# A change to a kernel

A Trainium2 kernel in Tile. Each change is traced through the code before it is run; then its result is given, and at the end why.

## The inputs

From the reference program:

~~~python
D_MODEL = 1024
BATCH = 1
SEQ = 512
DEPTH = 1
CTX_LEN = 256
GRID_W = 64
RET_W = D_MODEL // 2
RET_HEADS = 4
RET_HEAD_DIM = RET_W // RET_HEADS
FOURIER_W = D_MODEL - RET_W
FOURIER_GROUPS = 4
FOURIER_GROUP_DIM = FOURIER_W // FOURIER_GROUPS
MIX_W = RET_W + FOURIER_W
IN_W = 4 * RET_W + FOURIER_W
D_FF = ((8 * D_MODEL // 3 + 127) // 128) * 128
CONV_WIDTH = 3
CHUNK = 128
ROPE_BASE = 10000.0
NORM_EPS = 1e-6
N_MOD = 6
CONV_WIDTH_2 = D_MODEL // 2
CONV_KERNEL = 31
N_HEADS = 8
HEAD_DIM = 64
ATT_WIDTH = N_HEADS * HEAD_DIM
N_BRANCH = 2
D_FF_2 = -(-8 * D_MODEL // (3 * 256)) * 256
IN_COLS = 2 * CONV_WIDTH_2 + 3 * ATT_WIDTH + N_BRANCH * D_MODEL
Q_BLOCK = 128
EPS = 1e-6
_drawn_inputs = setup_inputs
def setup_inputs(seed=0):
    out = dict(first_inputs(seed))
    for name, value in second_inputs(seed + 1).items():
        if name != "x":
            out[name + "_2"] = value
    return out
def setup_inputs(seed=0):
    import zlib
    import numpy as np
    out = dict(_drawn_inputs(seed))
    spreads = {}
    factors = {'conv_b': 5.012,
     'pre_mix_g_2': 5.974,
     'post_mix_g_2': 6.766,
     'pre_ffn_g_2': 16.84,
     'post_ffn_g_2': 29.122,
     'conv_b_2': 8.0,
     'conv_ln_g_2': 29.369,
     'conv_ln_b_2': 28.141}
    for name, (base, spread) in spreads.items():
        noise = np.random.default_rng([zlib.crc32(name.encode()), seed]).standard_normal(out[name].shape)
        drawn = base * np.exp(spread * noise) if base else spread * noise
        out[name] = __import__('jax').numpy.asarray(drawn.astype(out[name].dtype))
    for name, factor in factors.items():
        out[name] = (out[name] * factor).astype(out[name].dtype)
    return out
~~~

## The kernel

This version passes the check below. Parts that the changes do not touch are left out, as marked.

~~~python
import math
import numpy as np
import concourse.bass as bass
import concourse.tile as tile
from concourse import mybir
F32 = mybir.dt.float32
F32R = mybir.dt.float32r
BF16 = mybir.dt.bfloat16
AF = mybir.ActivationFunctionType
ALU = mybir.AluOpType
AX = mybir.AxisListType
P = 128
SEQ, D, CTX = 512, 1024, 256
D_FF = 2816
CK = 31
# ... lines 16 to 22 stand in the diff
PRE = 0
SLOTS = {3: 2, 4: 2, 5: 2, 6: 2, 7: 2, 8: 2}
AH = (1, 0, 2)
FINE = 2
SEGS = (4, 4, 4, 4, 6)
AFTER = (1, 1, 1, 1, 5)
WAIT = (3, 3, 3, 3)
EXTRA = lambda full: {[n for n, e in enumerate(full) if e[3] == k][3] for k in ('out','wo')}
ADA_A, ADA_B = 6, 3
def constants():
    f = np.float32
    c = {}
    c["ident"] = np.eye(P, dtype=f)
    i = np.arange(P)
    lower = (i[:, None] >= i[None, :]).astype(f)
    c["tri"] = np.concatenate([-lower, lower], axis=1)
    m, q = i[:, None], i[None, :]
    c["dpos"] = np.concatenate(
        [np.maximum(q - m, 0), np.maximum(m - q, 0), np.broadcast_to(q + 1, (P, P)), np.broadcast_to(P - q, (P, P))],
        axis=1,
    ).astype(f)
    c["ppos"] = np.stack([127 - i, i, 255 - i, 127 - i, i, 128 + i, 0 * i + 128, 0 * i], axis=1).astype(f)
    t = np.arange(SEQ)
    freqs = (f(10000.0) ** (-np.arange(32, dtype=f) / f(32))).astype(f)
    ang = np.concatenate(
        [(t // 64).astype(f)[:, None] * freqs, (t % 64).astype(f)[:, None] * freqs], axis=1
    ).astype(f)
    cos, sin = np.cos(ang).astype(f), np.sin(ang).astype(f)
    c["rope"] = np.ascontiguousarray(np.concatenate([cos, sin], axis=1))
    tt = t.astype(np.int64)
    kc, ks = np.arange(257), np.arange(1, 256)
    angc = 2 * np.pi * ((tt[:, None] * kc[None]) % SEQ) / SEQ
    angs = 2 * np.pi * ((tt[:, None] * ks[None]) % SEQ) / SEQ
    c["dft_l"] = (np.concatenate([np.cos(angc), np.sin(angs)], axis=1) / np.sqrt(SEQ)).astype(f)
    ae = 2 * np.pi * ((i[:, None] * i[None]) % P) / P
    c["dft_d"] = (np.concatenate([np.cos(ae), np.sin(ae)], axis=1) / np.sqrt(P)).astype(f)
    return c
class Kernel:
    def __init__(self, nc, tc, d, sb, cpool, psp, dram):
# ... lines 62 to 69 stand in the diff
    def ps(self, shape=(P, 512)):
        return self.psp.tile(list(shape), F32, tag="ps", name=self.nm("ps"))
    def t2(self, shape=(P, 512), dt=F32):
        return self.sb.tile(list(shape), dt, tag="t2", bufs=8, name=self.nm("t2"))
    def s8(self, shape, dt=F32):
        return self.sb.tile(list(shape), dt, tag="s8", bufs=10, name=self.nm("s8"))
    def sm(self, shape, dt=F32):
        return self.sb.tile(list(shape), dt, tag="sm", bufs=8, name=self.nm("sm"))
# ... lines 78 to 81 left out
        return self.cp.tile(list(shape), dt, tag=n, name=n, bufs=1)
    def mm3(self, out, lh, ll, rh, rl, start, stop):
        mm = self.nc.tensor.matmul
        mm(out, lh, rh, start=start, stop=False)
        mm(out, ll, rh, start=False, stop=False)
        mm(out, lh, rl, start=False, stop=stop)
# ... lines 88 to 97 stand in the diff
        if wait == 0:
            self._advance(item)
        return item
    def _advance(self, item):
        while item[0] <= 0:
# ... lines 103 to 105 left out
            else:
                w = next(item[1], None)
            if w is None:
                item[0] = None
                self.live.remove(item)
# ... lines 111 to 121 stand in the diff
                self._advance(item)
    def finish(self, *items):
        while any(i[0] is not None for i in items):
            self.tick()
    def flush_background(self):
        for steps in (self.bg, self.bg2):
            while steps:
                steps.pop(0)()
    def dense(self, out, parts):
        n, cost = len(parts), 0
        for i, (lh, ll, rh, rl) in enumerate(parts):
            self.mm3(out, lh, ll, rh, rl, i == 0, i == n - 1)
            cost += out.shape[-1]
            if cost >= 2048:
                cost = 0
                self.tick()
    def set_stream(self, order, ahead=2):
        self.order, self.ready, self.pos, self.done, self.ahead = order, {}, 0, 0, ahead
    def _emit(self, i):
        nc = self.nc
        kind, src, shape, extra = self.order[i]
        raw = self.sb.tile([P, 2048], F32, tag="raw", bufs=2, name=self.nm("raw"))
        rv = raw.rearrange("p (a b) -> p a b", a=shape[0])
        if kind == "w2":
            rv = raw.rearrange("p (a t b) -> p a t b", a=shape[0], t=2)
            for t in range(2):
                nc.sync.dma_start(out=rv[:, :, t, :], in_=src[t])
        else:
            nc.sync.dma_start(out=rv, in_=src)
        if kind == "ada":
            extra(raw)
            return
        if i in self.extra:
            hi, lo = self.s8([P, 2048], F32R), self.s8([P, 2048], F32R)
        else:
            hi = self.sb.tile([P, 2048], F32R, tag="wh", bufs=3, name=self.nm("wh"))
            lo = self.sb.tile([P, 2048], F32R, tag="wl", bufs=3, name=self.nm("wl"))
# ... lines 159 to 165 stand in the diff
            lo.rearrange("p (a b) -> p a b", a=a),
        )
    def chunk(self, key, ahead=None):
        while self.order[self.pos][0] == "ada":
            if self.done <= self.pos:
                self._emit(self.pos)
                self.done = self.pos + 1
            self.pos += 1
        i = self.pos
        assert self.order[i][3] == key, (self.order[i][3], key)
        self.pos += 1
        self.prefetch(self.ahead if ahead is None else ahead)
        return self.ready.pop(i)
    def prefetch(self, want):
        j = i = self.pos - 1
        while j < len(self.order):
# ... lines 182 to 185 left out
            if j >= self.done:
                self._emit(j)
                self.done = j + 1
            j += 1
    def ada_block(self, w, b, sv, col, kind, dst, mul_):
        nc = self.nc
        st = {}
        def step(raw, c):
            r = raw.rearrange("p (j f) -> p j f", j=2)
            if c == 0:
                st["acc"] = self.sb.tile([P, 1024], F32, tag="adaacc", bufs=1, name=self.nm("adaacc"))
                nc.gpsimd.memset(st["acc"], 0.0)
                nc.gpsimd.dma_start(out=st["acc"][0:1, :], in_=b[:, col : col + 1024])
                st["dst"] = dst()
                st["mul"] = mul_() if kind == "G" else None
                if kind == "G":
                    nc.gpsimd.dma_start(out=st["dst"], in_=st["mul"][0].partition_broadcast(P))
            acc = st["acc"]
            for jj in range(2):
                j = 2 * c + jj
                nc.vector.scalar_tensor_tensor(acc, r[:, jj], sv[:, j : j + 1], acc, op0=ALU.mult, op1=ALU.add)
            if c < 3:
                return
# ... lines 209 to 220 stand in the diff
                    nc.tensor.matmul(pg, self.ones, lo, start=False, stop=True)
# ... lines 222 to 238 stand in the diff
            for c in range(4)
        ]
    def square(self, src, ss, i, n):
        nc = self.nc
        junk = self.sb.tile([P, 512], BF16, tag="junk", bufs=1, name=self.nm("junk"))
        nc.scalar.activation(junk[:, : src.shape[-1]], src, AF.Square, accum_out=ss[:, 1 + i : 2 + i])
# ... lines 245 to 249 left out
    def power(self, ss):
        r = self.sm([P, 1])
        self.nc.gpsimd.tensor_tensor(r, ss[:, 0:1], self.mhalf, op=ALU.pow)
        return r
    def rstd(self, srcs, n):
        ss = self.sm([P, 4])
        for i, s in enumerate(srcs):
            self.square(s, ss, i, n)
        return self.power(ss)
    def post_norm(self, yG, ss, xt):
        r = self.power(ss)
        for hf in range(2):
            sl = slice(hf * 512, hf * 512 + 512)
            self.nc.vector.scalar_tensor_tensor(xt[:, sl], yG[hf], r, xt[:, sl], op0=ALU.mult, op1=ALU.add)
    def pre_norm(self, xt, tt, A, B, hh, hl, wait):
# ... lines 265 to 267 left out
        for hf in range(2):
            xn = self.t2()
            nc.vector.tensor_scalar(xn, xt[:, hf * 512 : hf * 512 + 512], r, None, op0=ALU.mult)
            xns.append(xn)
        yield wait
        for hf in range(2):
            xn = xns[hf]
            ps = self.ps()
            for q in range(4):
                nc.tensor.transpose(ps[:, q * P : q * P + P], xn[:, q * P : q * P + P], self.ident)
            h = xn
            for q in range(4):
                k = hf * 4 + q
                sl = slice(q * P, q * P + P)
                if hf == 0:
                    nc.scalar.activation(h[:, sl], ps[:, sl], AF.Identity, scale=A[:, k : k + 1], bias=B[:, k : k + 1])
                else:
                    nc.vector.tensor_scalar(
                        h[:, sl], ps[:, sl], A[:, k : k + 1], B[:, k : k + 1], op0=ALU.mult, op1=ALU.add
                    )
            hv = h.rearrange("p (k t) -> p k t", k=4)
            ks = slice(hf * 4, hf * 4 + 4)
            ts = slice(tt * P, tt * P + P)
            self.split(hv, hh[:, ks, ts], hl[:, ks, ts], eng="act")
    def load_x(self, src):
        self.x = [self.s8([P, 2, D]) for _ in range(2)]
        for i in range(2):
            self.nc.gpsimd.dma_start(
                out=self.x[i], in_=src[i * 256 : i * 256 + 256, :].rearrange("(t p) c -> p t c", p=P))
    def xt(self, tt):
        return self.x[tt // 2][:, tt % 2, :]
    def new_h(self):
        self.hh = self.sb.tile([P, 8, 512], F32R, tag="hh", bufs=1, name=self.nm("hh"))
        self.hl = self.sb.tile([P, 8, 512], F32R, tag="hl", bufs=1, name=self.nm("hl"))
    def columns(self, parts, eng):
        nc = self.nc
        n = sum(r for _, r, _ in parts)
        rows = self.t2([P, P])
        at = 0
        for name, r, src in parts:
            eng.dma_start(out=rows[at : at + r, :], in_=src)
            at += r
        yield 6
        ps = self.ps()
        nc.tensor.transpose(ps[:, :n], rows[:n, :], self.ident[:n, :n])
        t = self.const([P, n], name="cols")
        nc.vector.tensor_copy(t, ps[:, :n])
        at = 0
        for name, r, _ in parts:
            self.cols[name] = t[:, at : at + r]
            at += r
    def rows_of(self, name, lo=None, hi=None):
# ... lines 320 to 322 left out
        if lo is not None:
            ap = ap[:, lo:hi]
        return ap.rearrange("o (r p) -> (o r) p", p=P)
    def build(self):
        nc, d = self.nc, self.d
        self.cols = {}
        self.ident = self.const([P, P], name="ident")
        x0 = [self.s8([P, 2, D]) for _ in range(2)]
        xc = self.s8([P, 2, D])
# ... lines 332 to 336 left out
        self.onesf = self.const([P, P], name="onesf")
        nc.gpsimd.memset(self.onesf, 1.0)
        self.ones = self.const([P, P], F32R, name="ones")
# ... lines 340 to 347 left out
        def ada_load(k2):
            out = []
            for base in (1024, 0):
                if k2 % 2 == 0:
                    raw = self.s8([P, 8, 256])
                else:
                    raw = self.sb.tile([P, 8, 256], F32, tag="raw", bufs=2, name=self.nm("raw"))
# ... lines 355 to 358 left out
        def ada_mm(k2, raws):
            ps = self.ps()
            for n, raw in enumerate(raws):
# ... lines 362 to 366 left out
                hi = self.sb.tile([P, 8, 256], F32R, tag="wh", bufs=3, name=self.nm("wh"))
                lo = self.sb.tile([P, 8, 256], F32R, tag="wl", bufs=3, name=self.nm("wl"))
# ... lines 369 to 408 left out
        def norm_in(xt, tt, ctx):
            r = self.rstd([xt[:, 0:512], xt[:, 512:1024]], D)
            for hf in range(2):
# ... lines 412 to 416 left out
                pv = ps.rearrange("p (k t) -> p k t", k=4)
                ts = slice(tt * P, tt * P + P)
                dst = xnTc[:, hf * 4 : hf * 4 + 4, ts] if ctx else xnT[hf][:, :, ts]
# ... lines 420 to 423 left out
        for tt in range(2):
# ... lines 425 to 427 left out
        for tt in range(2, 4):
            norm_in(x0[tt // 2][:, tt % 2, :], tt, False)
        self.new_h()
        hh, hl = self.hh, self.hl
# ... lines 432 to 434 left out
        def modulate0(k, ctx):
            h = self.t2([P, 256 if ctx else 512])
            src = xnTc[:, k, :] if ctx else xnT[k // 4][:, k % 4, :]
# ... lines 438 to 443 left out
        def ada_tr(k2, pa):
# ... lines 445 to 452 left out
            ks = slice(2 * k2, 2 * k2 + 2)
# ... lines 454 to 456 left out
            nc.vector.scalar_tensor_tensor(A0[:, ks], A0[:, ks], 1.0, gb, op0=ALU.add, op1=ALU.mult)
            bb = cols["bada"][:, ks].unsqueeze(2).to_broadcast([P, 2, 2])
            nc.vector.tensor_tensor(B0[:, ks], m[:, 2:4], bb, op=ALU.add)
        acc = [None] * 6
        wks = [wk, None]
        def keys(ks, which):
            for k in ks:
                if k == 4 and wks[1] is None:
                    wks[1] = self.chunk("k")
                wh, wl = wks[k // 4]
                for a in which:
                    if acc[a] is None:
                        acc[a] = self.ps()
                    ts = slice((a % 4) * P, (a % 4) * P + P)
                    lh, ll = (hh, hl) if a < 4 else (hch, hcl)
                    self.mm3(acc[a], lh[:, k, ts], ll[:, k, ts], wh[:, k % 4, :], wl[:, k % 4, :], k == 0, k == 7)
        LAT, CT = (0, 1, 2, 3), (4, 5)
        for k2 in range(4):
            ks = (2 * k2, 2 * k2 + 1)
            if k2 == 2:
                self.rows = self.s8([P, 2, 1024])
            pa = pas[k2] if k2 < len(pas) else ada_mm(k2, raws[k2])
            if k2 < 3 and len(raws) == k2 + 1:
                raws.append(ada_load(k2 + 1))
# ... lines 481 to 483 left out
            for k in ks:
# ... lines 485 to 491 left out
            for k in ks:
# ... lines 493 to 496 left out
        self.mixer1(hh, hl, hch, hcl, acc)
# ... lines 498 to 500 left out
    def late_columns(self):
        ro, g = self.rows_of, self.nc.gpsimd
        cwv = ro("conv_w")
        for parts in (
# ... lines 505 to 510 left out
        ):
            self.spawn(self.columns(parts, g))
    def make_stream(self):
        d, vec, cols = self.d, self.vec, self.cols
        def b512(w, k0, c0):
            return w.rearrange("(k p) f -> p k f", p=P)[:, k0 : k0 + 4, c0 : c0 + 512]
# ... lines 517 to 524 left out
        w_in2, w_o2 = d["w_in_2"][0], d["w_o_2"][0]
        wfi, wfo = d["w_ffn_in_2"][0], d["w_ffn_out_2"][0]
        order = []
        def add(kind, src, shape, key):
            order.append((kind, src, shape, key))
        for nm_, c0 in (("k", 512), ("v", 1024), ("f", 2048)):
            for c in range(2):
                add("w", b512(w_in, 4 * c, c0), (4, 512), nm_)
        add("w", d["dft_l"].rearrange("(k p) f -> p k f", p=P), (4, 512), "dft")
        for nm_, c0 in (("q", 0), ("g", 1536)):
            for c in range(2):
                add("w", b512(w_in, 4 * c, c0), (4, 512), nm_)
        for hf in range(2):
            for c in (1, 0):
                add("w", b512(w_out, 4 * c, hf * 512), (4, 512), "out")
        self.segs = []
        i = 0
        for n in SEGS:
            self.segs.append(list(range(i, i + n)))
            i += n
        def ffn_order(wu, wd):
            for s, seg in enumerate(self.segs):
                for j, t in enumerate(seg):
                    add("w2", apair(wu, t * P, D_FF + t * P), (8, 256), "up")
                    if s > 0 and j == self.down_after(s):
                        for t2_ in self.segs[s - 1][::2]:
                            add("w", b1024(wd, t2_), (2, 1024), "down")
            for t2_ in self.segs[-1][::2]:
                add("w", b1024(wd, t2_), (2, 1024), "down")
# ... lines 554 to 565 stand in the diff
                add("w", a256(w_in2, 3584 + j * 256), (8, 256), s_)
            elif s_[:2] == "yc":
                add("w", b512(d["w_conv_out_2"][0], 0, j * 512), (4, 512), s_)
            else:
                add("w", b512(d["w_att_out_2"][0], 0, j * 512), (4, 512), s_)
        for hf in range(2):
            for c in range(2):
                add("w", b512(w_o2, 4 * c, hf * 512), (4, 512), "wo")
# ... lines 574 to 582 left out
        ad += one(4096, "A", const(vec["Af"]), col("gf1")) + one(3072, "B", const(vec["Bf"]), None)
        ad += one(5120, "G", Gf, const(d["g_ffn_post"]))
        ad += two(1024, "A", const(vec["A1"]), col("g12")) + two(0, "B", const(vec["B1"]), None)
        ad += two(4096, "A", const(vec["A2"]), col("g22")) + two(3072, "B", const(vec["B2"]), None)
        ad += two(2048, "G", Ga, const(d["post_mix_g_2"]))
        last = two(5120, "G", Gf, const(d["post_ffn_g_2"]))
        ffn2 = [n for n, e in enumerate(order) if e[3] == "up"][22]
        keys_ = [e[3] for e in order]
        out0, up0, u0 = keys_.index("out"), keys_.index("up"), keys_.index("u")
        slots = dict(SLOTS)
        first, end = up0 + ADA_A, u0 - ADA_B
        for i in range(24):
# ... lines 595 to 601 stand in the diff
            full.append(e)
            for _ in range(slots.get(n, 0)):
                full.append(ad.pop(0))
        self.set_stream(full)
        self.extra = EXTRA(full)
        kk = [e[3] if e[0] != "ada" else None for e in full]
        n2 = [n for n, k in enumerate(kk) if k == "wo"][-1]
# ... lines 609 to 615 stand in the diff
    def mixer1(self, hh, hl, hch, hcl, acc):
        nc, d, cols = self.nc, self.d, self.cols
        dec = self.const([P, 8], name="dec")
        nc.gpsimd.dma_start(out=dec[:, 0:4], in_=d["ret_decay_fwd"][0].partition_broadcast(P))
        nc.gpsimd.dma_start(out=dec[:, 4:8], in_=d["ret_decay_bwd"][0].partition_broadcast(P))
        ppos = self.const([P, 8], name="ppos")
        nc.gpsimd.dma_start(out=ppos, in_=d["ppos"])
        tab = self.s8([P, 4, 512])
# ... lines 624 to 629 left out
        dpos = self.t2()
        nc.gpsimd.dma_start(out=dpos, in_=d["dpos"])
        dd = self.t2([P, 256])
        nc.gpsimd.dma_start(out=dd, in_=d["dft_d"])
        lg = self.const([P, 8], name="lg")
        t = self.sm([P, 8])
# ... lines 636 to 643 left out
        for i, (l, p) in enumerate(((lgf, 0), (lgb, 1), (lgf, 2), (lgf, 3), (lgb, 4), (lgb, 5), (lgf, 6), (lgb, 6))):
# ... lines 645 to 655 left out
        self.split(dd, ddh, ddl)
        hv = lambda ap: ap.rearrange("p (h c) -> p h c", h=4)
        def bc(ap, n):
            return ap.unsqueeze(2).to_broadcast([P, 4, n])
        def apply_rope(dst, ps, tt, scale):
            s = self.t2()
            nc.scalar.activation(s, ps, AF.Copy, scale=scale)
            v = s.rearrange("p (h s c) -> p h s c", h=4, s=2)
            cos = cosT[:, tt, :].unsqueeze(1).unsqueeze(1).to_broadcast([P, 4, 2, 64])
            sn = sinT[:, tt, :].unsqueeze(1).unsqueeze(1).to_broadcast([P, 4, 2, 64])
            m2 = self.t2()
            m2v = m2.rearrange("p (h s c) -> p h s c", h=4, s=2)
            nc.gpsimd.tensor_tensor(m2v, v[:, :, ::-1, :], sn, op=ALU.mult)
            nc.vector.tensor_tensor(dst.rearrange("p (h s c) -> p h s c", h=4, s=2), v, cos, op=ALU.mult)
            dv = dst.rearrange("p (h s c) -> p h s c", h=4, s=2)
            nc.vector.tensor_tensor(dv[:, :, 0], dv[:, :, 0], m2v[:, :, 0], op=ALU.subtract)
            nc.vector.tensor_tensor(dv[:, :, 1], dv[:, :, 1], m2v[:, :, 1], op=ALU.add)
        kk = self.s8([P, 4, 512])
        ckv = self.s8([P, 2, 2, 512])
        for a in range(2):
            nc.scalar.copy(ckv[:, a, 0, :], acc[4 + a])
        for a in range(4):
            apply_rope(kk[:, a, :], acc[a], a, 1.0)
        def proj(w, tt, lh=hh, ll=hl):
            ps = self.ps()
            ts = slice(tt * P, tt * P + P)
            self.dense(ps, [
                (lh[:, k, ts], ll[:, k, ts], w[k // 4][0][:, k % 4, :], w[k // 4][1][:, k % 4, :]) for k in range(8)])
            return ps
        vv = self.s8([P, 4, 512])
        w = [self.chunk("v") for _ in range(2)]
        for tt in range(2):
            nc.scalar.copy(ckv[:, tt, 1, :], proj(w, tt, hch, hcl))
        sf = self.const([P, 4, P], name="sf")
        def context():
            for dr in range(2):
                kws = []
                for a in range(2):
                    kw = self.t2()
                    nc.vector.tensor_tensor(hv(kw), hv(ckv[:, a, 0, :]), bc(wts[:, 2 + 2 * dr + a, :], P), op=ALU.mult)
                    kws.append(kw)
                yield 4
                ps = self.ps()
                for h in range(4):
                    hs = slice(h * P, h * P + P)
                    for a in range(2):
                        nc.tensor.matmul(ps[:, hs], kws[a][:, hs], ckv[:, a, 1, hs], start=(a == 0), stop=(a == 1))
                nc.scalar.copy(sf if dr == 0 else stb[:, 3], hv(ps))
        stb = self.s8([P, 4, 4, P])
        ctx = self.spawn(context())
        for tt in range(4):
            nc.scalar.copy(vv[:, tt, :], proj(w, tt))
        def state(dr, n):
            z = self.t2()
            nc.vector.tensor_tensor(hv(z), hv(kk[:, n, :]), bc(wts[:, dr, :], P), op=ALU.mult)
            yield 1
# ... lines 712 to 728 left out
        for tt in range(4):
# ... lines 730 to 759 left out
        def chunk(n):
# ... lines 761 to 771 left out
            st = state(0, n) if n < 3 else None
# ... lines 773 to 810 left out
            ts = slice(n * P, n * P + P)
# ... lines 812 to 814 left out
        for tt in range(4):
# ... lines 816 to 820 left out
        for tt in range(4):
# ... lines 822 to 826 left out
    def out_proj(self, key, mh, ml, order, G, A, B, needs=()):
# ... lines 828 to 831 left out
        w.append(self.chunk(key, ahead=0))
        self.h_ready = [None] * 4
        for group in ((0, 1), (2, 3)):
            for hf in range(2):
                for tt in group:
# ... lines 837 to 839 left out
                    ts = slice(tt * P, tt * P + P)
# ... lines 841 to 859 left out
    def up(self, ps, w, t, hh, hl, cs=slice(0, 512), nk=8):
        wh, wl = w
        fs = slice(t * P, t * P + P)
        self.dense(ps[:, cs], [(wh[:, k, fs], wl[:, k, fs], hh[:, k, cs], hl[:, k, cs]) for k in range(nk)])
# ... lines 864 to 875 left out
    def ffn(self, blk):
        nc, cols = self.nc, self.cols
        hh, hl = self.hh, self.hl
# ... lines 879 to 893 left out
        def act(pa, pb, t, gh, gl):
# ... lines 895 to 901 left out
            self.split(a, gh, gl)
        def down(s, g):
            seg = self.segs[s]
            w = [self.chunk("down") for _ in seg[::2]]
# ... lines 906 to 908 left out
            for tt in range(4):
                ss, yG = self.ssb([P, 4]), []
                for hf in range(2):
                    ps = self.ps()
                    ts, cs = slice(tt * P, tt * P + P), slice(hf * 512, hf * 512 + 512)
                    self.dense(ps, [
                        (g[i][0][:, ts], g[i][1][:, ts], w[i // 2][0][:, i % 2, cs], w[i // 2][1][:, i % 2, cs])
                        for i in range(len(seg))])
                    yy = y[tt // 2][:, tt % 2, cs]
                    if s == 0:
                        nc.scalar.copy(yy, ps)
                    else:
                        nc.vector.tensor_tensor(yy, ps, yy, op=ALU.add)
                    if last:
                        self.square(yy, ss, hf, D)
                        yG.append(self.t2())
                        (nc.vector if tt == 3 else nc.gpsimd).tensor_tensor(yG[hf], yy, G[:, cs], op=ALU.mult)
                if last:
# ... lines 927 to 929 left out
                    if blk == 1:
                        nc.scalar.dma_start(out=self.xs[tt * P : tt * P + P, :], in_=xt)
                        self.h_ready.append(self.spawn(
                            self.pre_norm(xt, tt, self.vec["A1"], self.vec["B1"], self.hh, self.hl, WAIT[tt]), urgent=URGENT))
# ... lines 934 to 936 left out
        for s, seg in enumerate(self.segs):
            gh, gl = self.s8([P, 4, 512], F32R), self.s8([P, 4, 512], F32R)
            g = [(gh[:, i, :], gl[:, i, :]) for i in range(4)]
            if len(seg) > 4:
                gm = self.s8([P, 4, 512], F32R)
                g += [(gm[:, i, :], gm[:, 2 + i, :]) for i in range(2)]
            if s == 0:
                self.up_first("up", lambda i, pa, pb: act(pa, pb, seg[i], *g[i]))
            for j in range(2 if s == 0 else 0, len(seg)):
                w = self.chunk("up")
                pa, pb = self.ps(), self.ps()
                self.up(pa, w, 0, hh, hl)
                self.up(pb, w, 1, hh, hl)
# ... lines 950 to 957 left out
    def mixer2(self):
        nc, d, cols = self.nc, self.d, self.cols
        hh, hl = self.hh, self.hl
        u = self.s8([P, 4, 512])
        ca = self.s8([P, 4, 512])
        half = self.sb.tile([P, 1024], F32, tag="adaacc", bufs=1, name=self.nm("taps"))
        def conv_steps(j):
            cw = lambda k: cols["cw2"][:, k * 4 + j : k * 4 + j + 1]
            def first():
                if j == 3:
                    nc.scalar.activation(
                        ca[:, j, :], u[:, j, :], AF.Identity, scale=cw(CK - 1), bias=cols["cb2"][:, j : j + 1])
                    return
                nc.vector.tensor_scalar(
                    ca[:, j, :], u[:, j, :], cw(CK - 1), cols["cb2"][:, j : j + 1], op0=ALU.mult, op1=ALU.add)
            def tap(sh):
                w = cw(CK - 1 - sh)
                if j == 3:
                    m = half[:, sh % 2 * 512 : sh % 2 * 512 + SEQ - sh]
                    nc.scalar.activation(m, u[:, j, : SEQ - sh], AF.Identity, scale=w)
                    nc.gpsimd.tensor_tensor(ca[:, j, sh:], ca[:, j, sh:], m, op=ALU.add)
                    return
                nc.vector.scalar_tensor_tensor(
                    ca[:, j, sh:], u[:, j, : SEQ - sh], w, ca[:, j, sh:], op0=ALU.mult, op1=ALU.add)
            return [first] + [(lambda sh=sh: tap(sh)) for sh in range(1, CK)]
        last = {}
        def ev_u(j, pv, pg):
            s = self.t2()
            last["sig"] = nc.scalar.activation(s, pg, AF.Sigmoid)
            nc.vector.tensor_tensor(u[:, j, :], pv, s, op=ALU.mult)
            if j < 3:
                self.bg += conv_steps(j)
            else:
                self.bg2 = conv_steps(j)
        self.rate = RATE
        self.up_first("u", ev_u)
        for j in range(2, 4):
            w = self.chunk("u")
            pv, pg = self.ps(), self.ps()
# ... lines 997 to 1010 stand in the diff
        nc.vector.tensor_copy(tri, nt)
        ntri, msk = tri[:, 0], tri[:, 1]
        nbig = self.const([P, P], F32R, name="nbig")
        nc.vector.tensor_scalar(nbig, self.ident, -1e30, None, op0=ALU.mult)
        nones = self.const([P, P], F32R, name="nones")
        nc.vector.tensor_scalar(nones, self.onesf, -1.0, None, op0=ALU.mult)
# ... lines 1017 to 1022 stand in the diff
                ps = self.ps()
                self.up(ps, w, t, hh, hl)
                nc.scalar.activation(dst[:, j, :], ps, AF.Copy, scale=sc)
        def gcs(j):
            if j % 2 == 0:
                gc[j // 2] = self.s8([P, 4, 512])
            w = self.chunk(f"gc{j}")
            for t in range(2):
                ps = self.ps()
                self.up(ps, w, t, hh, hl)
                n = 2 * j + t
                nc.vector.tensor_copy(gc[n // 4][:, n % 4, :], ps)
# ... lines 1035 to 1037 left out
        def head(h):
            j, b = h // 2, slice(64 * (h % 2), 64 * (h % 2) + 64)
            zs = [self.ps(), self.ps(), self.ps()]
            for i in (1, 3, 2, 0):
                u_, c0, c1 = AT[i]
                mm(zs[u_][:, c0:c1], kT[b, j, i * P : i * P + P], qT[b, j, i * P : 512], start=i < 3)
                mm(zs[u_][:, c0 : c0 + P], nbig, msk, start=False)
            L = [None] * 3
            for u_ in (1, 2, 0):
                n = WD[u_]
                t = self.t2()
                act(t[:, :n], zs[u_][:, :n], AF.Abs)
                act(t[:, :n], t[:, :n], AF.Exp, scale=-1.0)
                act(t[:, :n], t[:, :n], AF.Ln, bias=1.0)
                nc.vector.scalar_tensor_tensor(t[:, :n], zs[u_][:, :n], 0.0, t[:, :n], op0=ALU.max, op1=ALU.add)
                lh, ll = self.t2(dt=F32R), self.t2(dt=F32R)
                self.split(t[:, :n], lh[:, :n], ll[:, :n], eng="dve")
                L[u_] = (lh, ll)
            yield 3
            for i in (3, 2, 1, 0):
                u_, c0, c1 = AT[i]
                for i2 in range(3, i - 1, -1):
                    u2, d0, d1 = AT[i2]
                    for pc in L[u2]:
                        mm(zs[u_][:, c1 - (d1 - d0) : c1], ntri if i2 == i else nones, pc[:, d0:d1], start=False)
            a = [None] * 3
            for u_ in (2, 1, 0):
                n = WD[u_]
                t = self.t2()
                act(t[:, :n], zs[u_][:, :n], AF.Exp)
                ah, al = self.t2(dt=F32R), self.t2(dt=F32R)
# ... lines 1069 to 1074 stand in the diff
                u_, c0, c1 = AT[i]
                self.mm3(ps[:, i * P : 512], vh[:, i, vs], vl[:, i, vs], a[u_][0][:, c0:c1], a[u_][1][:, c0:c1],
                         i == 0, i == 3)
            self.split(ps[b, :], oTh[b, j, :], oTl[b, j, :])
        with self.tc.issue_after(last["sig"].ins):
            table = nc.scalar.preload_act_table_set("natural_log_exp_and_others")
# ... lines 1081 to 1111 stand in the diff
            for j in range(4):
# ... lines 1113 to 1122 stand in the diff
                tv, pv.rearrange("p (k c) -> p k c", k=4), self.ident.unsqueeze(1).to_broadcast([P, 4, P]), op=ALU.mult)
            v = self.sm([P, 8])
# ... lines 1125 to 1131 stand in the diff
                    pr[:, k * P : k * P + P], v[:, 4 + k : 5 + k].to_broadcast([P, P]), self.ident, start=True, stop=True)
# ... lines 1133 to 1144 stand in the diff
            with self.tc.issue_after(last["exp"].ins):
                last["silu"] = nc.scalar.activation(
# ... lines 1147 to 1156 stand in the diff
            for t in range(2):
                ps = self.ps()
                self.up(ps, w, t, hh, hl)
                s = self.t2()
                with self.tc.issue_after(last["silu"].ins):
                    nc.scalar.activation(s, ps, AF.Sigmoid)
# ... lines 1163 to 1168 stand in the diff
                self.up(ps, w, q, oTh, oTl, nk=4)
                s = sg[t]
# ... lines 1171 to 1177 stand in the diff
                ps = self.ps()
# ... lines 1179 to 1186 stand in the diff
        self.load_x(self.xs)
        merge(1, w, 3, gates(3))
        self.out_proj("wo", mh, ml, (0, 1), self.rows[:, 0, :], self.vec["A2"], self.vec["B2"])
def tile_kernel(nc, tc, d):
    with (
        tc.tile_pool(name="cst", bufs=1) as cst,
        tc.tile_pool(name="sb", bufs=1) as sb,
# ... lines 1194 to 1204 left out
def kernel(**inputs):
# ... lines 1206 to 1210 left out
    for name, a in named:
        arrays[f"in_{name}"] = a
        d[name] = nc.dram_tensor(f"in_{name}", a.shape, mybir.dt.from_np(a.dtype), kind="ExternalInput").ap()
    d["out"] = nc.dram_tensor("out_0", _OUT[0], mybir.dt.from_np(np.dtype(_OUT[1])), kind="ExternalOutput").ap()
# ... lines 1215 to 1218 left out
~~~

## The check

Each version is built for the chip and then run in the instruction-level simulator with its race detector on. The run must end, and the outputs must be finite and agree with the reference within bounds. A version can fail by a data race, a semaphore race, a deadlock, NaN or inf, wrong values, a read of memory that it has not written, or a refusal by the build. The simulator fills memory that was never written with NaN and refuses most reads of bytes that still belong to an earlier tile. Tile gives a tile its slot at its first write; tiles of one tag take their slots in the order in which the code first writes them, while other ready work may be reordered; a deadlock over slots is found when the kernel is built. The race detector takes semaphore waits and drains, with what follows from them, as order. Queue order serves between TensorE's matmuls and transposes, except in the row-tile case below; on another engine it does not order a compute instruction's write after an earlier compute instruction's read, whatever the distance. It also counts as data races, when nothing orders them, two engines on one PSUM bank and 32-partition quadrant, reads included; two matmuls from different row tiles of one tiling mode into one bank and quadrant; and two Pool instructions in which different Q7 cores both read or both write the same 16 partitions, the cores being counted from each operand's start partition. A wait on an engine's compute instruction covers its earlier compute instructions. Most reads of SBUF or PSUM bytes last written under another tensor's name are refused, padding included.

## Change 1, to the kernel above

~~~diff
--- before.py
+++ after.py
@@ -16,7 +16,14 @@
 EPS = 1e-6
 RS = 128.0 ** -0.5
 URGENT = 400
-RATE = 3
+RATE = 1
+RA, RB = (8,0,2), (5,1,5)
+LNW = 0
+LNP = 4
+LN1, LN2, LN3 = 1, 2, 2
+HU, LU = 0, 0
+ATT = 'qk0 v2 qk1 gc0 qk2 gc1 qk3 gc2 gc3 ga0 ga1'
+HEADS = {'qk0': 0, 'v2': 1, 'qk1': 2, 'gc0': 3, 'qk2': 4, 'gc1': 5, 'qk3': 6, 'gc2': 7}
 SMALL = 'sync'
 SMALL2 = 'gpsimd'
 DORD = 'v x0 x1 X1 a0 k c'.split()
@@ -62,8 +69,8 @@
         self.nc, self.tc, self.d = nc, tc, d
         self.sb, self.cp, self.psp, self.dram = sb, cpool, psp, dram
         self.n = 0
-        self.bg, self.bg2, self.rate = [], [], 0
-        self.live = []
+        self.bg, self.bg2, self.rate, self.credit = [], [], 0, 0
+        self.live, self.blocks = [], 0
     def nm(self, s):
         self.n += 1
         return f"{s}_{self.n}"
@@ -88,10 +95,10 @@
     def split(self, src, hi, lo, eng="act"):
         nc = self.nc
         if eng == "act":
-            nc.scalar.copy(hi, src)
+            a = nc.scalar.copy(hi, src)
         else:
-            nc.vector.tensor_copy(hi, src)
-        nc.vector.tensor_tensor(lo, src, hi.bitcast(F32), op=ALU.subtract)
+            a = nc.vector.tensor_copy(hi, src)
+        return a, nc.vector.tensor_tensor(lo, src, hi.bitcast(F32), op=ALU.subtract)
     def spawn(self, gen, wait=0, urgent=0):
         item = [wait, gen, urgent]
         self.live.append(item)
@@ -111,11 +118,13 @@
                 return
             item[0] += w
     def tick(self):
-        for _ in range(self.rate):
-            if self.bg:
-                self.bg.pop(0)()
-        if self.bg2:
-            self.bg2.pop(0)()
+        self.credit += self.rate
+        n, self.credit = int(self.credit), self.credit % 1
+        for steps, n, at in ((self.bg, n, 1), (self.bg2, self.rate and 1, 0)):
+            for step in steps[:n]:
+                with self.tc.issue_after(self.anchor[at].ins):
+                    step()
+            del steps[:n]
         for item in list(self.live):
             if item[0] is not None:
                 item[0] -= 1
@@ -159,7 +168,7 @@
         pieces = FINE if i in self.fine else 1
         for n in range(pieces):
             sl = slice(n * 2048 // pieces, (n + 1) * 2048 // pieces)
-            self.split(raw[:, sl], hi[:, sl], lo[:, sl])
+            self.anchor = self.split(raw[:, sl], hi[:, sl], lo[:, sl])
         a = shape[0]
         self.ready[i] = (
             hi.rearrange("p (a b) -> p a b", a=a),
@@ -209,12 +218,20 @@
             self.spawn(reduce(acc))
         def reduce(acc):
             dst = st["dst"]
-            yield 8
-            mul = mul_() if kind == "A" else None
+            parts = []
+            self.blocks += 1
+            early = self.blocks <= 3
+            R0, R1, R2 = RA if early else RB
+            yield R0
             for hf in range(2):
-                hi, lo = self.t2(dt=F32R), self.t2(dt=F32R)
-                self.split(acc[:, hf * 512 : hf * 512 + 512], hi, lo)
-                yield 2
+                if hf == 0 or not R1:
+                    for h2 in range(2) if R1 else (hf,):
+                        hi, lo = self.t2(dt=F32R), self.t2(dt=F32R)
+                        self.split(acc[:, h2 * 512 : h2 * 512 + 512], hi, lo)
+                        parts.append((hi, lo))
+                    yield R2
+                mul = mul_() if kind == "A" else None
+                hi, lo = parts[hf]
                 if kind == "G":
                     pg = self.ps()
                     nc.tensor.matmul(pg, self.ones, hi, start=True, stop=False)
@@ -222,17 +239,32 @@
                     sl = slice(hf * 512, hf * 512 + 512)
                     nc.vector.tensor_tensor(dst[:, sl], pg, dst[:, sl], op=ALU.mult)
                     continue
-                ps = self.ps()
-                for q in range(4):
-                    o = ps[:, 2 * q : 2 * q + 2]
-                    nc.tensor.matmul(o, hi[:, q * P : q * P + P], self.ones[:, 0:2], start=True, stop=False)
-                    nc.tensor.matmul(o, lo[:, q * P : q * P + P], self.ones[:, 0:2], start=False, stop=True)
+                if early:
+                    ps = self.ps()
+                    for q in range(4):
+                        o = ps[:, 2 * q : 2 * q + 2]
+                        nc.tensor.matmul(o, hi[:, q * P : q * P + P], self.ones[:, 0:2], start=True, stop=False)
+                        nc.tensor.matmul(o, lo[:, q * P : q * P + P], self.ones[:, 0:2], start=False, stop=True)
+                    ks = slice(hf * 4, hf * 4 + 4)
+                    if kind == "A":
+                        nc.vector.scalar_tensor_tensor(
+                            dst[:, ks], ps[:, 0:8:2], 1.0, mul[:, ks], op0=ALU.add, op1=ALU.mult)
+                    else:
+                        nc.vector.tensor_copy(dst[:, ks], ps[:, 0:8:2])
+                    continue
+                ps, t, m = self.ps(), self.t2(), self.sm([P, 4])
+                nc.tensor.matmul(ps, self.ones, hi, start=True, stop=False)
+                nc.tensor.matmul(ps, self.ones, lo, start=False, stop=True)
+                tv = t.rearrange("p (k c) -> p k c", k=4)
+                nc.vector.tensor_tensor(
+                    tv, ps.rearrange("p (k c) -> p k c", k=4), self.ident.unsqueeze(1).to_broadcast([P, 4, P]),
+                    op=ALU.mult)
                 ks = slice(hf * 4, hf * 4 + 4)
                 if kind == "A":
-                    nc.vector.scalar_tensor_tensor(
-                        dst[:, ks], ps[:, 0:8:2], 1.0, mul[:, ks], op0=ALU.add, op1=ALU.mult)
+                    nc.vector.tensor_reduce(m, tv, axis=AX.X, op=ALU.add)
+                    nc.vector.scalar_tensor_tensor(dst[:, ks], m, 1.0, mul[:, ks], op0=ALU.add, op1=ALU.mult)
                 else:
-                    nc.vector.tensor_copy(dst[:, ks], ps[:, 0:8:2])
+                    nc.vector.tensor_reduce(dst[:, ks], tv, axis=AX.X, op=ALU.add)
         wv = w.rearrange("(p j) c -> p j c", j=8)
         return [
             ("ada", wv[:, 2 * c : 2 * c + 2, col : col + 1024], (2, 1024), (lambda raw, c=c: step(raw, c)))
@@ -554,12 +586,13 @@
         ffn_order(w_up, w_down)
         for j in range(4):
             add("w2", apair(w_in2, j * P, 512 + j * P), (8, 256), "u")
-        for c in range(2):
-            add("w", b512(w_in2, 4 * c, 2048), (4, 512), "v2")
         for s_ in self.ORDER2:
-            j = int(s_[2])
+            j = int(s_[-1])
             if s_[:2] == "qk":
                 add("w2", apair(w_in2, 1024 + j * P, 1536 + j * P), (8, 256), s_)
+            elif s_ == "v2":
+                for c in range(2):
+                    add("w", b512(w_in2, 4 * c, 2048), (4, 512), s_)
             elif s_[:2] == "gc":
                 add("w", a256(w_in2, 2560 + j * 256), (8, 256), s_)
             elif s_[:2] == "ga":
@@ -595,7 +628,7 @@
             n = first + i * (end - first) // 24
             slots[n] = slots.get(n, 0) + 1
         for i in range(4):
-            slots[ffn2 + i] = 1
+            slots[ffn2 + 10 + i] = 1
         ad += last
         full = []
         for n, e in enumerate(order):
@@ -609,7 +642,7 @@
         self.fine = set()
         for st in (kk.index("up"), kk.index("u"), n2 + 1):
             self.fine |= set(range(st, st + 3))
-    ORDER2 = ["qk0", "gc0", "qk1", "gc1", "qk2", "gc2", "qk3", "gc3", "ga0", "yc0", "yc1", "ya0", "ga1", "ga2", "ya1", "ga3"]
+    ORDER2 = (ATT + " yc0 yc1 ya0 ga2 ya1 ga3").split()
     @staticmethod
     def down_after(s):
         return AFTER[s]
@@ -997,14 +1030,6 @@
             self.up(pv, w, 0, hh, hl)
             self.up(pg, w, 1, hh, hl)
             ev_u(j, pv, pg)
-        vh, vl = self.s8([P, 4, 512], F32R), self.s8([P, 4, 512], F32R)
-        w = [self.chunk("v2") for _ in range(2)]
-        for tt in range(4):
-            ps = self.ps()
-            ts = slice(tt * P, tt * P + P)
-            self.dense(ps, [
-                (hh[:, k, ts], hl[:, k, ts], w[k // 4][0][:, k % 4, :], w[k // 4][1][:, k % 4, :]) for k in range(8)])
-            self.split(ps, vh[:, tt, :], vl[:, tt, :])
         nt = self.t2([P, 2, P])
         nc.gpsimd.dma_start(out=nt, in_=d["tri"].rearrange("p (a c) -> p a c", a=2))
         tri = self.const([P, 2, P], F32R, name="tri")
@@ -1017,6 +1042,17 @@
         qT, kT = self.s8([P, 4, 512]), self.s8([P, 4, 512])
         oTh, oTl = self.s8([P, 4, 512], F32R), self.s8([P, 4, 512], F32R)
         gc = [None, None]
+        vh, vl = self.s8([P, 4, 512], F32R), self.s8([P, 4, 512], F32R)
+        done = []
+        def values():
+            w = [self.chunk("v2") for _ in range(2)]
+            for tt in range(4):
+                ps = self.ps()
+                ts = slice(tt * P, tt * P + P)
+                self.dense(ps, [
+                    (hh[:, k, ts], hl[:, k, ts], w[k // 4][0][:, k % 4, :], w[k // 4][1][:, k % 4, :]) for k in range(8)])
+                self.split(ps, vh[:, tt, :], vl[:, tt, :])
+            done.append(True)
         def qk(j):
             w = self.chunk(f"qk{j}")
             for t, dst, sc in ((0, qT, 0.125), (1, kT, 1.0)):
@@ -1069,6 +1105,8 @@
                 self.split(t[:, :n], ah[:, :n], al[:, :n])
                 a[u_] = (ah, al)
             yield 2
+            while not done:
+                yield 1
             ps = self.ps()
             vs = slice(j * P, j * P + P)
             for i in range(4):
@@ -1081,31 +1119,27 @@
         def act(*a, **k):
             with self.tc.issue_after(table.ins):
                 last["exp"] = nc.scalar.activation(*a, **k)
-        qk(0)
-        hd = [self.spawn(head(0))]
-        gcs(0)
-        hd.append(self.spawn(head(1)))
-        qk(1)
-        self.finish(*hd[:1])
-        hd.append(self.spawn(head(2)))
-        gcs(1)
-        self.finish(*hd[:2])
-        hd.append(self.spawn(head(3)))
-        qk(2)
-        self.finish(*hd[:3])
-        hd.append(self.spawn(head(4)))
-        gcs(2)
-        self.finish(*hd[:4])
-        hd.append(self.spawn(head(5)))
-        qk(3)
-        self.finish(*hd[:5])
-        hd.append(self.spawn(head(6)))
-        gcs(3)
-        self.flush_background()
+        gs = []
+        def gas(j):
+            if j == 0:
+                self.flush_background()
+                ln.append(self.spawn(norm(), wait=LNW, urgent=LU))
+                gs.append(self.s8([P, 4, 512]))
+            w = self.chunk(f"ga{j}")
+            for t in range(2):
+                ps = self.ps()
+                self.up(ps, w, t, hh, hl)
+                nc.scalar.copy(gs[0][:, 2 * j + t, :], ps)
         def norm():
+            def total(t, parts):
+                for n, p in enumerate(parts):
+                    eng = nc.gpsimd if n < len(parts) - LNP else nc.vector
+                    eng.tensor_tensor(t, *((p, parts[n + 1]) if n == 0 else (t, p)), op=ALU.add) if n != 1 else None
+            tm = self.t2()
+            total(tm, [ca[:, j, :] for j in range(4)])
+            yield LN1
             pm = self.ps()
-            for j in range(4):
-                nc.tensor.matmul(pm, self.onesf, ca[:, j, :], start=(j == 0), stop=(j == 3))
+            nc.tensor.matmul(pm, self.onesf, tm, start=True, stop=True)
             for j in range(4):
                 nc.vector.scalar_tensor_tensor(ca[:, j, :], pm, -1.0 / 512, ca[:, j, :], op0=ALU.mult, op1=ALU.add)
             sqs = []
@@ -1113,10 +1147,10 @@
                 sq = self.t2()
                 nc.scalar.activation(sq, ca[:, j, :], AF.Square)
                 sqs.append(sq)
-            yield 1
+            total(sqs[0], sqs)
+            yield LN2
             pv = self.ps()
-            for j in range(4):
-                nc.tensor.matmul(pv, self.onesf, sqs[j], start=(j == 0), stop=(j == 3))
+            nc.tensor.matmul(pv, self.onesf, sqs[0], start=True, stop=True)
             t = self.t2()
             tv = t.rearrange("p (k c) -> p k c", k=4)
             nc.vector.tensor_tensor(
@@ -1125,7 +1159,7 @@
             nc.vector.tensor_reduce(v[:, 0:4], tv, axis=AX.X, op=ALU.add)
             nc.vector.tensor_scalar(v[:, 0:4], v[:, 0:4], 1.0 / 512, EPS, op0=ALU.mult, op1=ALU.add)
             nc.gpsimd.tensor_tensor(v[:, 4:8], v[:, 0:4], self.mhalf.to_broadcast([P, 4]), op=ALU.pow)
-            yield 1
+            yield LN3
             pr = self.ps()
             for k in range(4):
                 nc.tensor.matmul(
@@ -1133,12 +1167,18 @@
             for j in range(4):
                 nc.vector.tensor_tensor(ca[:, j, :], ca[:, j, :], pr, op=ALU.mult)
             yield 0
-        ln = self.spawn(norm())
-        self.finish(*hd)
-        hd.append(self.spawn(head(7)))
-        self.finish(ln)
+        ln, hd = [], []
+        for st in ATT.split():
+            if st == "v2":
+                values()
+            else:
+                {"qk": qk, "gc": gcs, "ga": gas}[st[:2]](int(st[2]))
+            h = HEADS.get(st)
+            if h is not None:
+                self.finish(*hd[: max(h - 1, 0)])
+                hd.append(self.spawn(head(h), urgent=HU))
+        self.finish(*hd, *ln)
         self.rate = 0
-        self.finish(*hd)
         uh, ul = self.s8([P, 4, 512], F32R), self.s8([P, 4, 512], F32R)
         for j in range(4):
             s = self.t2()
@@ -1147,10 +1187,9 @@
                     s, ca[:, j, :], AF.Silu, scale=cols["lng"][:, j : j + 1], bias=cols["lnb"][:, j : j + 1])
             self.split(s, uh[:, j, :], ul[:, j, :])
         with self.tc.issue_after(last["silu"].ins):
-            for g in gc:
+            for g in gc + gs:
                 nc.scalar.activation(g, g, AF.Sigmoid)
-        mh = [self.s8([P, 4, 512], F32R) for _ in range(2)]
-        ml = [self.s8([P, 4, 512], F32R) for _ in range(2)]
+        mh, ml = [None] * 2, [None] * 2
         def gates(j):
             w = self.chunk(f"ga{j}")
             out = []
@@ -1163,6 +1202,8 @@
                 out.append(s)
             return out
         def merge(c, w, j, sg):
+            if j % 2 == 0:
+                mh[c], ml[c] = self.s8([P, 4, 512], F32R), self.s8([P, 4, 512], F32R)
             for t in range(2):
                 q = 2 * (j % 2) + t
                 ps = self.ps()
@@ -1171,7 +1212,6 @@
                 nc.vector.tensor_tensor(s, ps, s, op=ALU.mult)
                 nc.vector.tensor_tensor(s, s, gc[c][:, q, :], op=ALU.add)
                 self.split(s, mh[c][:, q, :], ml[c][:, q, :])
-        sg = gates(0)
         for c in range(2):
             w = self.chunk(f"yc{c}")
             for q in range(4):
@@ -1179,8 +1219,8 @@
                 self.up(ps, w, q, uh, ul, nk=4)
                 nc.vector.tensor_tensor(gc[c][:, q, :], ps, gc[c][:, q, :], op=ALU.mult)
         w = self.chunk("ya0")
-        merge(0, w, 0, sg)
-        merge(0, w, 1, gates(1))
+        for j in range(2):
+            merge(0, w, j, [gs[0][:, 2 * j + t, :] for t in range(2)])
         sg = gates(2)
         w = self.chunk("ya1")
         merge(1, w, 2, sg)
~~~

### Trace

1. Hunks in order.
- Constants: `RATE` 3 to 1, plus `RA`, `RB`, `LN*`, `HU`, `LU`, `ATT`, `HEADS`.
- `__init__`: adds `credit` and `blocks`.
- `split` returns its two instructions.
- `tick`: steps run under `issue_after(self.anchor[at].ins)`, and `_emit` sets `anchor`.
- `reduce`: new yields; from block 4 on, a full 512-column `ps`, a `t2` and an `sm`.
- Stream: "v2" moves inside `ORDER2`, and the `last` ada slots move by 10.
- `mixer2`: `values()` replaces the inline v2 code; head has `while not done`; new `gas`, `norm` with `total`, and a driver loop; `gs` is a new s8 tile; `mh`/`ml` are made in `merge`.

2. Can `self.anchor` be read before it exists? `__init__` does not set it. `for step in steps[:n]` reads it only when a step exists. `bg` fills only in `ev_u`, after many calls of `_emit`, so it is set. The credit is 0+1, so n=1 and the remainder is 0. `self.rate and 1` gives 1 for `bg2`. `del steps[:n]` edits the same list that `bg +=` extends. No step is lost or run twice.

3. Stream order against use. The order is qk0, v2 (two entries), qk1, gc0, qk2, gc1, qk3, gc2, gc3, ga0, ga1, yc0, yc1, ya0, ga2, ya1, ga3. The driver follows `ATT`, then the `yc` loop, `chunk("ya0")`, `gates(2)`, `chunk("ya1")`, `gates(3)`. `int(s_[-1])` gives 2 for "v2" and is unused there. The assert in `chunk` holds at each entry.

4. `reduce`. Early blocks (8, 0, 2): `if hf == 0 or not R1` is true for both halves, each splits its own half and yields 2. That is the old sequence, with `mul_()` read two ticks later. Later blocks (5, 1, 5): hf=0 splits both halves, yields 5, and hf=1 skips the body and uses `parts[1]`. The whole takes 10 ticks against 12 before, so the consumers are not traced ahead of `dst`.
Arithmetic: ones^T times hi+lo puts each column's sum on every partition. Multiplying by `ident` per 128-block and reducing over X leaves sum[k*128+p] at [p,k], which is what the old narrow matmuls gave. The group starts at `hi` and stops at `lo` in one bank. The vector instruction has one PSUM input, `ps`, and SBUF `ident`, which is legal. For kind "B", `m` is never written or read, so nothing reads unwritten bytes there.

5. The `last` slots at `ffn2 + 10 + i`. Entry 22 of "up" is the first of the second ffn, which has 22 ups and 11 downs. The block is emitted by entry 13 or so. Its reduce needs 10 ticks, and G is read only in the final down. This is early enough.

6. s8, ten slots. Live at the first write of `gc[1]`: rows, u, ca, qT, kT, vh, vl, oTh, oTl, gc[0], so `gc[1]` is the eleventh. Does u end first? Each 8-part dense ticks twice. After `ev_u(3)`: qk0 4, v2 8, qk1 4, gc0 4, qk2 4, gc1 4, qk3 4, then 2 inside gc2, 34 in all. `bg2` with its 31 steps is done. `bg` had 93 steps and has used 34 plus roughly 8, so about 50 reads of u come later in the code than `tensor_copy(gc[1]...)`.

7. Is that a cycle? The copy to `gc[1]` waits for a slot, while ready work may pass it. Taps in the rest of gc2 are anchored to the split of ga0, prefetched two ahead. With three `wh` slots, ga0 takes qk3's, free after qk3's matmuls. Taps in gc3 are anchored to ga1's split, which takes gc2's slot, free after gc2's matmuls. Those need two PSUM tiles, not their evacuation. The remaining taps come from `flush_background`, which calls `steps.pop(0)()` with no anchor. So u can be freed without `gc[1]`. A second exit exists: head(7), spawned after gc2, makes the last reads of qT and kT in its first stage.

8. PSUM under that wait: gc2 and gc3 can hold four tiles, head 7 three, head 6's output one. That is eight, and the tap route of step 7 needs only gc2's two. The ps buffer count is in left-out lines. No closed cycle appears.

9. `gs` is first written in `gas(0)`, after all head-7 z matmuls in the code; qT and kT are dead, so it has a slot. Later: rows, oTh, oTl, gc0, gc1, gs, uh, ul are eight once ca is spent, and mh[0], ml[0] make ten. mh[1], ml[1] follow the end of uh, ul, gs and gc0. Then rows, oTh, oTl, gc1, four mh/ml and two x tiles are ten. The fourth wo piece comes after `merge`, when oTh, oTl and gc1 are ending.

10. Head 0 and `done`. It is spawned after qk0, takes 3+2 ticks in `values()`, then yields 1 until `done.append(True)`. It holds six t2 tiles (ah, al three times). `head(1)` is spawned before the next tick and asks for t, lh, ll: seventh, eighth, ninth of eight. Head 0's closing matmuls are traced inside qk1, later, but they need only vh, vl and a ps tile, none of which waits on head 1's t2. As ready work they pass the blocked subtract. The earlier schedule also had head 1 spawned 4 ticks in, against 5 needed, so the overlap is the same in kind. `finish(*hd[:1])` comes when `done` is set, so the loop ends.

11. `norm`. `len(parts) - LNP` is 0, so all adds are on vector: n=0 writes p0+p1, n=1 is skipped, n=2 and n=3 add. For `total(sqs[0], sqs)` the first add is exactly in place. Then `onesf` times the total gives the same sums as four matmuls. `flush_background()` runs before `norm()` is spawned, so `ca` is complete. At its start head 7 holds six t2 tiles and `tm` is the seventh; the squares come a tick later, when head 7's output is also traced.

12. `merge(0, w, j, [gs...])`: gs holds raw copies, then `for g in gc + gs` applies Sigmoid before any merge. Indices 2j+t for j=0,1 cover 0..3. `ps` times gs runs in place on vector, then the split reads it. `gates(0)` and `gates(1)` are gone with their uses. The Silu is issued after `last["exp"]`, whose last value is set, since `finish(*hd, *ln)` precedes it.

13. Weighing. Names, order, sums and shapes agree. The riskiest new access is the first write of `gc[1]` with about fifty taps of u outstanding and some anchored. It is closed by the unanchored `steps.pop(0)()` and by anchors that reach only gc2's matmuls. A slot deadlock at build is the leftover risk, with t2 pressure behind it. The forecast is a pass.

Verdict before the run: it passes the check (chance of passing: 77 in 100).

### Result

The version passed the check.

## Why change 1 passed

A near version read memory that it had not written, or went out of bounds:

~~~text
RuntimeError: Attempt to read data for sbuf tensor s8_868_5486 (id: 630) accessed memory that's potentially conflicting with
  - s8_673_4125 (line 80, 
~~~

From that version to this one:

~~~diff
--- before.py
+++ after.py
@@ -20,4 +20,6 @@
 RA, RB = (8,0,2), (5,1,5)
 LNW = 0
+LNP = 4
+LN1, LN2, LN3 = 1, 2, 2
 HU, LU = 0, 0
 ATT = 'qk0 v2 qk1 gc0 qk2 gc1 qk3 gc2 gc3 ga0 ga1'
@@ -1042,4 +1044,5 @@
         gc = [None, None]
         vh, vl = self.s8([P, 4, 512], F32R), self.s8([P, 4, 512], F32R)
+        done = []
         def values():
             w = [self.chunk("v2") for _ in range(2)]
@@ -1050,4 +1053,5 @@
                     (hh[:, k, ts], hl[:, k, ts], w[k // 4][0][:, k % 4, :], w[k // 4][1][:, k % 4, :]) for k in range(8)])
                 self.split(ps, vh[:, tt, :], vl[:, tt, :])
+            done.append(True)
         def qk(j):
             w = self.chunk(f"qk{j}")
@@ -1102,4 +1106,6 @@
                 a[u_] = (ah, al)
             yield 2
+            while not done:
+                yield 1
             ps = self.ps()
             vs = slice(j * P, j * P + P)
@@ -1126,7 +1132,13 @@
                 nc.scalar.copy(gs[0][:, 2 * j + t, :], ps)
         def norm():
+            def total(t, parts):
+                for n, p in enumerate(parts):
+                    eng = nc.gpsimd if n < len(parts) - LNP else nc.vector
+                    eng.tensor_tensor(t, *((p, parts[n + 1]) if n == 0 else (t, p)), op=ALU.add) if n != 1 else None
+            tm = self.t2()
+            total(tm, [ca[:, j, :] for j in range(4)])
+            yield LN1
             pm = self.ps()
-            for j in range(4):
-                nc.tensor.matmul(pm, self.onesf, ca[:, j, :], start=(j == 0), stop=(j == 3))
+            nc.tensor.matmul(pm, self.onesf, tm, start=True, stop=True)
             for j in range(4):
                 nc.vector.scalar_tensor_tensor(ca[:, j, :], pm, -1.0 / 512, ca[:, j, :], op0=ALU.mult, op1=ALU.add)
@@ -1136,8 +1148,8 @@
                 nc.scalar.activation(sq, ca[:, j, :], AF.Square)
                 sqs.append(sq)
-            yield 1
+            total(sqs[0], sqs)
+            yield LN2
             pv = self.ps()
-            for j in range(4):
-                nc.tensor.matmul(pv, self.onesf, sqs[j], start=(j == 0), stop=(j == 3))
+            nc.tensor.matmul(pv, self.onesf, sqs[0], start=True, stop=True)
             t = self.t2()
             tv = t.rearrange("p (k c) -> p k c", k=4)
@@ -1148,5 +1160,5 @@
             nc.vector.tensor_scalar(v[:, 0:4], v[:, 0:4], 1.0 / 512, EPS, op0=ALU.mult, op1=ALU.add)
             nc.gpsimd.tensor_tensor(v[:, 4:8], v[:, 0:4], self.mhalf.to_broadcast([P, 4]), op=ALU.pow)
-            yield 1
+            yield LN3
             pr = self.ps()
             for k in range(4):
~~~

The riskiest place is head 0's closing `mm3`, which reads `vh[:, i, vs]` and `vl[:, i, vs]` for all four `i`. Head 0 is spawned after `qk(0)` and its yields are 3 and 2, so it reaches that read on the fifth tick of `values()`. Each 8-part dense there ticks twice (8 × 512 columns, a tick per 2048), so the fifth tick falls inside the dense of `tt` = 2. Only `vh[:, 0, :]` and `vh[:, 1, :]` have been written in program order by then.

Tile orders a read after the writes traced before it. A write traced later cannot protect it, and indices 2 and 3 of the slot would still hold an earlier tile's bytes. `while not done: yield 1` holds the generator back until `done.append(True)`, which follows the fourth split, so every write is traced first.

The near version lacks exactly those lines. Its message reports a read of `s8_868_5486` over bytes that still conflict with `s8_673_4125`. Likely the first is `vh` or `vl`; the message names no kernel variable. The remaining differing lines change `norm`, whose s8 reads, of `ca`, follow `flush_background()`. The deciding rule is the stated one that the simulator refuses most reads of bytes that still belong to an earlier tile, these matmul reads among them, applied to the traced order in the code.

On a chip. No chip run of this version is shown, and a pass in the simulator leaves that open.

The trace in hindsight. The forecast was right. Step 10 decided it: head 0 "takes 3+2 ticks in `values()`, then yields 1 until `done.append(True)`", against the 8 ticks of `values()`. It did not spell out that the fifth tick lies in `tt` = 2 with two slices unwritten. The recount agrees: 34 ticks, 93 and 31 conv steps, ten s8 tiles at both peaks. Step 8 rested on a left-out PSUM buffer count, step 5 partly on left-out FFN lines. The pass settles the slot doubts of steps 7 to 10 for the build and the simulator.

To carry over. When a producer's code is moved after the spawn of a generator that reads its tile, count the ticks to the generator's read against the ticks to the producer's last write, and look for a guard that forces the read to be traced later.
